# A change to a kernel

A Trainium2 kernel in Tile. Each change is traced through the code before it is run; then its result is given, and at the end why.

## The reference

~~~python
import math
import jax, jax.numpy as jnp
from jax import lax
import numpy as np
D_MODEL = 1024
BATCH = 1
SEQ = 512
DEPTH = 1
CHUNK = 64
LEFT_CHUNKS = 8
BAND = LEFT_CHUNKS + 1
N_HEADS = 16
HEAD_DIM = 64
D_ATTN = N_HEADS * HEAD_DIM
MAX_REL = 128
D_RNN = D_MODEL
N_RG_BLOCKS = 16
RG_BLOCK = D_RNN // N_RG_BLOCKS
CONV_W = 4
RG_C = 8.0
D_FF = ((8 * D_MODEL // 3 + 255) // 256) * 256
IN_COLS = 3 * D_ATTN + 2 * D_RNN + 2 * D_MODEL
EPS = 1e-6
NEG_INF = -1e30
kernel_name = "hybrid_chunked_attn_rglru_gated_block"
def rmsnorm(x, g):
    xf = x.astype(jnp.float32)
    var = jnp.mean(xf * xf, axis=-1, keepdims=True)
    return (xf * lax.rsqrt(var + EPS) * g.astype(jnp.float32)).astype(x.dtype)
def rel_bias_band(table):
    i = jnp.arange(CHUNK)[:, None]
    m = jnp.arange(BAND * CHUNK)[None, :]
    dist = i - m + LEFT_CHUNKS * CHUNK
    idx = jnp.clip(dist, -MAX_REL, MAX_REL) + MAX_REL
    return table[:, idx]
def chunked_band_attention(q, k, v, rel_table):
    B, S, _ = q.shape
    nc = S // CHUNK
    q = q.reshape(B, nc, CHUNK, N_HEADS, HEAD_DIM)
    k = k.reshape(B, nc, CHUNK, N_HEADS, HEAD_DIM)
    v = v.reshape(B, nc, CHUNK, N_HEADS, HEAD_DIM)
    pad = jnp.zeros((B, LEFT_CHUNKS, CHUNK, N_HEADS, HEAD_DIM), k.dtype)
    kp = jnp.concatenate([pad, k], axis=1)
    vp = jnp.concatenate([pad, v], axis=1)
    kb = jnp.concatenate([kp[:, j:j + nc] for j in range(BAND)], axis=2)
    vb = jnp.concatenate([vp[:, j:j + nc] for j in range(BAND)], axis=2)
    scale = 1.0 / math.sqrt(HEAD_DIM)
    s = jnp.einsum('bnqhd,bnkhd->bhnqk', q, kb).astype(jnp.float32) * scale
    s = s + rel_bias_band(rel_table).astype(jnp.float32)[None, :, None, :, :]
    key_chunk = jnp.arange(nc)[:, None] - LEFT_CHUNKS + (jnp.arange(BAND * CHUNK)[None, :] // CHUNK)
    valid = key_chunk >= 0
    s = jnp.where(valid[None, None, :, None, :], s, NEG_INF)
    p = jax.nn.softmax(s, axis=-1).astype(v.dtype)
    o = jnp.einsum('bhnqk,bnkhd->bnqhd', p, vb)
    return o.reshape(B, S, D_ATTN)
def causal_depthwise_conv(x, w, b):
    S = x.shape[1]
    xp = jnp.pad(x, ((0, 0), (CONV_W - 1, 0), (0, 0)))
    y = sum(xp[:, j:j + S] * w[j] for j in range(CONV_W))
    return y + b
def rg_lru(x, w_r, b_r, w_i, b_i, lam):
    B, S, D = x.shape
    xb = x.reshape(B, S, N_RG_BLOCKS, RG_BLOCK)
    r = jax.nn.sigmoid(jnp.einsum('bsnd,nde->bsne', xb, w_r).reshape(B, S, D) + b_r)
    i = jax.nn.sigmoid(jnp.einsum('bsnd,nde->bsne', xb, w_i).reshape(B, S, D) + b_i)
    log_a = -RG_C * r.astype(jnp.float32) * jax.nn.softplus(-lam.astype(jnp.float32))
    a = jnp.exp(log_a)
    mult = jnp.sqrt(-jnp.expm1(2.0 * log_a))
    bx = mult * (i * x).astype(jnp.float32)
    def combine(left, right):
        a1, b1 = left
        a2, b2 = right
        return a1 * a2, a2 * b1 + b2
    _, h = lax.associative_scan(combine, (a, bx), axis=1)
    return h.astype(x.dtype)
def setup_inputs(seed: int = 0) -> dict:
    key = jax.random.key(seed)
    ks = jax.random.split(key, 20)
    L = DEPTH
    def nrm(k, shape, fan_in):
        return jax.random.normal(k, shape, jnp.float32) * (fan_in ** -0.5)
    x = jax.random.normal(ks[0], (BATCH, SEQ, D_MODEL), jnp.float32)
    norm_mix_g = 1.0 + 0.05 * jax.random.normal(ks[1], (L, D_MODEL), jnp.float32)
    w_in = nrm(ks[2], (L, D_MODEL, IN_COLS), D_MODEL)
    b_merge = 0.01 * jax.random.normal(ks[3], (L, 2 * D_MODEL), jnp.float32)
    rel_table = 0.5 * jax.random.normal(ks[4], (L, N_HEADS, 2 * MAX_REL + 1), jnp.float32)
    w_attn_out = nrm(ks[5], (L, D_ATTN, D_MODEL), D_ATTN)
    conv_w = nrm(ks[6], (L, CONV_W, D_RNN), CONV_W)
    conv_b = 0.01 * jax.random.normal(ks[7], (L, D_RNN), jnp.float32)
    w_rg_r = nrm(ks[8], (L, N_RG_BLOCKS, RG_BLOCK, RG_BLOCK), RG_BLOCK)
    b_rg_r = 0.01 * jax.random.normal(ks[9], (L, D_RNN), jnp.float32)
    w_rg_i = nrm(ks[10], (L, N_RG_BLOCKS, RG_BLOCK, RG_BLOCK), RG_BLOCK)
    b_rg_i = 0.01 * jax.random.normal(ks[11], (L, D_RNN), jnp.float32)
    u = jax.random.uniform(ks[12], (L, D_RNN), jnp.float32, 0.9, 0.999)
    a0 = u ** (1.0 / RG_C)
    rg_lambda = jnp.log(a0) - jnp.log1p(-a0)
    w_rnn_out = nrm(ks[13], (L, D_RNN, D_MODEL), D_RNN)
    w_o = nrm(ks[14], (L, D_MODEL, D_MODEL), D_MODEL)
    norm_ffn_g = 1.0 + 0.05 * jax.random.normal(ks[15], (L, D_MODEL), jnp.float32)
    w_ffn_in = nrm(ks[16], (L, D_MODEL, 2 * D_FF), D_MODEL)
    w_ffn_out = nrm(ks[17], (L, D_FF, D_MODEL), D_FF)
    final_norm_g = 1.0 + 0.05 * jax.random.normal(ks[18], (D_MODEL,), jnp.float32)
    return {"x": x, "norm_mix_g": norm_mix_g, "w_in": w_in, "b_merge": b_merge,
            "rel_table": rel_table, "w_attn_out": w_attn_out, "conv_w": conv_w,
            "conv_b": conv_b, "w_rg_r": w_rg_r, "b_rg_r": b_rg_r, "w_rg_i": w_rg_i,
            "b_rg_i": b_rg_i, "rg_lambda": rg_lambda, "w_rnn_out": w_rnn_out, "w_o": w_o,
            "norm_ffn_g": norm_ffn_g, "w_ffn_in": w_ffn_in, "w_ffn_out": w_ffn_out,
            "final_norm_g": final_norm_g}
def reference(x, norm_mix_g, w_in, b_merge, rel_table, w_attn_out, conv_w, conv_b,
              w_rg_r, b_rg_r, w_rg_i, b_rg_i, rg_lambda, w_rnn_out, w_o,
              norm_ffn_g, w_ffn_in, w_ffn_out, final_norm_g):
    h = x
    splits = [D_ATTN, 2 * D_ATTN, 3 * D_ATTN, 3 * D_ATTN + D_RNN,
              3 * D_ATTN + 2 * D_RNN, 3 * D_ATTN + 2 * D_RNN + D_MODEL]
    for l in range(DEPTH):
        xn = rmsnorm(h, norm_mix_g[l])
        u = jnp.einsum('bsd,de->bse', xn, w_in[l])
        q, k, v, xr, gr, ga, gb = jnp.split(u, splits, axis=-1)
        ya = chunked_band_attention(q, k, v, rel_table[l]) @ w_attn_out[l]
        xc = causal_depthwise_conv(xr, conv_w[l], conv_b[l])
        hr = rg_lru(xc, w_rg_r[l], b_rg_r[l], w_rg_i[l], b_rg_i[l], rg_lambda[l])
        yb = (hr * jax.nn.gelu(gr)) @ w_rnn_out[l]
        gates = jax.nn.sigmoid(jnp.concatenate([ga, gb], axis=-1) + b_merge[l])
        g_a, g_b = jnp.split(gates, 2, axis=-1)
        h = h + (g_a * ya + g_b * yb) @ w_o[l]
        hn = rmsnorm(h, norm_ffn_g[l])
        gu = hn @ w_ffn_in[l]
        g, up = jnp.split(gu, 2, axis=-1)
        h = h + (jax.nn.silu(g) * up) @ w_ffn_out[l]
    return rmsnorm(h, final_norm_g)
_drawn_inputs = setup_inputs
def setup_inputs(seed=0):
    import zlib
    import numpy as np
    out = dict(_drawn_inputs(seed))
    spreads = {}
    factors = {'norm_mix_g': 2.9,
     'b_merge': 25.827,
     'conv_b': 3.199,
     'b_rg_r': 38.212,
     'b_rg_i': 34.542,
     'norm_ffn_g': 4.39}
    for name, (base, spread) in spreads.items():
        noise = np.random.default_rng([zlib.crc32(name.encode()), seed]).standard_normal(out[name].shape)
        drawn = base * np.exp(spread * noise) if base else spread * noise
        out[name] = __import__('jax').numpy.asarray(drawn.astype(out[name].dtype))
    for name, factor in factors.items():
        out[name] = (out[name] * factor).astype(out[name].dtype)
    return out
~~~

## The kernel

This version passes the check below. Parts that the changes do not touch are left out, as marked.

~~~python
from contextlib import ExitStack
import concourse.bass as bass
import concourse.tile as tile
from concourse import mybir
from concourse._compat import with_exitstack
from concourse.masks import make_identity
F32 = mybir.dt.float32
F32R = mybir.dt.float32r
AF = mybir.ActivationFunctionType
ALU = mybir.AluOpType
PSUM = bass.MemoryType.PSUM
P = 128
D = 1024
S = 512
# ... lines 15 to 28 left out
CW = 256
# ... lines 30 to 32 left out
def block_kernel(ctx: ExitStack, tc: tile.TileContext, x, norm_mix_g, w_in, b_merge, rel_table,
                 w_attn_out, conv_w, conv_b, w_rg_r, b_rg_r, w_rg_i, b_rg_i, rg_lambda,
                 w_rnn_out, w_o, norm_ffn_g, w_ffn_in, w_ffn_out, final_norm_g, out):
    nc = tc.nc
    pe, dve, act, pool, sp = nc.tensor, nc.vector, nc.scalar, nc.gpsimd, nc.sync
    def pool_of(name, bufs=1, side="left"):
        return tc.tile_pool(name=name, bufs=bufs, side=side, reuse_waits="tile")
    def opened(name, bufs=1, side="left"):
# ... lines 41 to 46 left out
    wp = ctx.enter_context(pool_of("wp", 2))
    tg_ = ctx.enter_context(pool_of("tg", 2))
# ... lines 49 to 56 left out
    def f(ap):
        return ap.bitcast(F32)
# ... lines 59 to 64 left out
    def split(hi, lo, src):
        act.activation(hi, src, AF.Copy)
        dve.tensor_sub(lo, src, f(hi))
    def split_pair(o, src):
        split(o[:, 0], o[:, 1], src)
    def cols(src, col, width=CW):
# ... lines 71 to 73 left out
    def plan(name, *parts, rows=0, kts=KT):
        index[name] = len(chunks)
        chunks.append((name, parts, rows, kts))
# ... lines 77 to 85 left out
    v_kinds = ("w11", "t1", "t2", "w22", "t3", "w21", "t4")
# ... lines 87 to 90 left out
    for kind in v_kinds:
# ... lines 92 to 98 left out
    o_kinds = ("w11", "w21", "t1", "t2", "w22", "t3", "t4")
    for kind in o_kinds:
        plan(f"o_{kind}")
    f_units = [f"f{w}{n}" for n in range(3) for w in "gu"]
    f_first = ("w11", "w21", "t4", "t1", "t2", "w22", "t3")
    for unit in f_units:
        for kind in f_first if unit == f_units[0] else v_kinds:
            plan(f"{unit}_{kind}")
    plain, paired = list(range(N_PLAIN)), list(range(N_PLAIN, FT // 2))
    def plan_out(cc, i):
        plan(f"fo{cc}_{i}", cols(w_ffn_out, cc * S, S), rows=2 * i * P, kts=2)
    def plan_block(kind, i):
        plan(f"{kind}_{i}", rows=2 * i * P)
# ... lines 112 to 117 left out
    for kind in ("t3b", "t4"):
# ... lines 119 to 123 left out
    whole, every = slice(0, CW), slice(0, S)
    raws = {}
    extra = {}
    def load(name, k):
        _, parts, rows, kts = chunks[index[name]]
        wide = sum(width for *_, width in parts)
        n = min(4 * CW // wide, kts - k)
        at = rows + k * P
        raw = wp.tile([P, n, wide], F32, tag="raw", bufs=3, name=f"raw_{name}_{k}")
        to = 0
        for src, col, width in parts:
            sp.dma_start(out=raw[:, :, to:to + width],
                         in_=src[at:at + n * P, col:col + width].rearrange("(k p) e -> p k e", p=P))
            to += width
        raws[name, k] = raw
    barrier = ["o_w11"]
    spare = [None]
    out_count = [0]
    out_room = [None]
    def out_home(name):
        n = out_count[0] = out_count[0] + 1
        pl, bufs = (wp, 4) if n % 7 in (1, 2, 3, 4) else (out_room[0], 3)
        return pl.tile([P, 2, 2, S], F32R, tag="whl", bufs=bufs, name=f"whl_{name}")
    lows = []
    def high_first(hi, lo, src):
        act.activation(hi, src, AF.Copy)
        lows.append(lambda: dve.tensor_sub(lo, src, f(hi)))
    def low_parts(n=0):
# ... lines 152 to 175 stand in the diff
        if kind == "t4":
            hl = spare[0].tile([P, 2, S], F32R, tag="act", bufs=13, name=f"whl_{name}")
        else:
            hl = out_home(name)
        if kind == "t4":
            if i not in t4_raw:
                raw = wp.tile([P, 2, S], F32, tag="raw", bufs=3, name=f"raw_{name}")
                for n, i_ in enumerate(paired[i - paired[0]:][:2]):
                    sp.dma_start(out=raw[:, n], in_=out_kept[i_][1, :, 0:S])
                    t4_raw[i_] = raw[:, n]
            raw = t4_raw[i]
        else:
            raw = wp.tile([P, 2, S], F32, tag="raw", bufs=3, name=f"raw_{name}")
        if kind == "t12":
            sp.dma_start(out=raw[:], in_=out_kept[i][:, :, S:].rearrange("c p n -> p c n"))
        elif kind == "t3b":
            sp.dma_start(out=raw[:, 0], in_=out_kept[i][0, :, 0:S])
            sp.dma_start(out=raw[:, 1], in_=w_ffn_out[rows + P:rows + 2 * P, S:])
        else:
            low_parts()
            high_first(hl[:, 0], hl[:, 1], raw)
            return lambda part, k, at=every: hl[:, part, at]
        low_parts()
        high_first(hl[:, 0], hl[:, 1], raw[:])
        return lambda part, k, at=every: hl[:, part, k, at]
    v_t1, v_t2 = [], []
    def v_raw(kind, kh, half, u):
        raw = wp.tile([P, 2, S], F32, tag="raw", bufs=3, name=f"raw_v_{kind}_{kh}{half}{u}")
        at = kh * S + u * CW
        for n, gr in enumerate(v_groups[half]):
            sp.dma_start(out=raw[:, :, n * CW:(n + 1) * CW],
                         in_=w_in[at:at + CW, C_V + gr * CW:C_V + (gr + 1) * CW].rearrange("(k p) e -> p k e", p=P))
        return raw[:]
    def v_weight_sums(u):
        b11, b12, b22 = v_raw("t", 0, 0, u), v_raw("t", 0, 1, u), v_raw("t", 1, 1, u)
        t1, t2 = (aw.tile([P, 2, S], F32, tag="v", bufs=4, name=f"v_t{n}_{u}")[:] for n in (1, 2))
        dve.tensor_sub(t1, b12, b11)
        dve.tensor_sub(t2, b22, t1)
        v_t1.append(t1)
        v_t2.append(t2)
    def v_weights(kind):
        hl = [wp.tile([P, 2, 2, S], F32R, tag="whl", bufs=4, name=f"whl_v_{kind}_{u}") for u in range(2)]
        for u in range(2):
            if kind == "t1":
                src = v_t1[u]
            elif kind in ("t2", "t4"):
                src = v_t2[u]
            elif kind == "t3":
                src = v_raw(kind, 0, 0, u)
                tc.keep_in_program_order(dve.tensor_sub(src, v_t2[u], src))
            else:
                src = v_raw(kind, int(kind[1]) - 1, int(kind[2]) - 1, u)
                if kind == "w21":
# ... lines 229 to 233 left out
    def kept_block(dst, w, kh, half, u):
        at = kh * S + u * CW
        sp.dma_start(out=dst, in_={"o": w_o, "f": w_ffn_in}[w][at:at + CW, half * S:half * S + S].rearrange("(k p) e -> p k e", p=P))
    def sums_kept(pl, w, u):
        tiles = [pl.tile([P, 2, S], F32R, tag=f"b{n}", name=f"{w}_b{n}_{u}")[:] for n in range(4)]
        b11, b12, b21, b22 = (f(b) for b in tiles)
        for n, b in enumerate((b11, b12, b21, b22)):
# ... lines 241 to 245 left out
        for n, b in ((1, b12), (2, b22), (3, b11)):
            if (w, n) in kept_sums:
                sp.dma_start(out=kept_sums[w, n][u], in_=b.rearrange("p k e -> p (k e)"))
        for n, hi, lo in ((3, tiles[1], tiles[0]), (4, tiles[3], tiles[2])):
            if (w, n) not in kept_parts:
                continue
            act.activation(hi, f(lo), AF.Copy)
            dve.tensor_sub(lo, f(lo), f(hi))
            for part, o in enumerate((hi, lo)):
                sp.dma_start(out=kept_parts[w, n][u][:, part * D:(part + 1) * D], in_=f(o).rearrange("p k e -> p (k e)"))
    o_room = []
    def kept_weights(w, kind):
        if (w, kind) == ("f", "t4"):
            hl = [[sums_room.tile([P, 2, S], F32R, tag=f"t{1 + u}{part}", bufs=1, name=f"whl_f_t4_{u}{part}") for part in range(2)]
                  for u in range(2)]
            for u in range(2):
                for part in range(2):
                    ins = sp.dma_start(out=f(hl[u][part][:]).rearrange("p k e -> p (k e)"), in_=kept_parts[w, 4][u][:, part * D:(part + 1) * D])
# ... lines 264 to 266 left out
        pl, bufs = (o_room[0], 2) if w == "o" and kind in ("w11", "t2", "t4") else (wp, 4)
        hl = [pl.tile([P, 2, 2, S], F32R, tag="whl", bufs=bufs, name=f"whl_{w}_{kind}_{u}") for u in range(2)]
        for u in range(2):
            if kind[0] == "t" and (w, int(kind[1])) in kept_parts:
                sp.dma_start(out=f(hl[u][:]).rearrange("p a k e -> p (a k e)"), in_=kept_parts[w, int(kind[1])][u])
                continue
            raw = wp.tile([P, 2, S], F32, tag="raw", bufs=3, name=f"raw_{w}_{kind}_{u}")
            if kind[0] == "w":
                kept_block(raw[:], w, int(kind[1]) - 1, int(kind[2]) - 1, u)
            else:
                sp.dma_start(out=raw[:].rearrange("p k e -> p (k e)"), in_=kept_sums[w, int(kind[1])][u])
            split(hl[u][:, 0], hl[u][:, 1], raw[:])
# ... lines 279 to 282 left out
    def f_raw(unit, kind, kh, side, u):
        wide = f_side(unit)
        f_loads[0] += 1
        pl, bufs = (room[0], 1) if f_loads[0] % 4 == 0 and room else (wp, 3)
        raw = pl.tile([P, 2, S], F32, tag="raw", bufs=bufs, name=f"raw_{unit}_{kind}_{kh}{side}{u}")
        at, col = kh * S + u * CW, "gu".index(unit[1]) * DFF + int(unit[2]) * 2 * S + side * wide
        sp.dma_start(out=raw[:, :, 0:wide], in_=w_ffn_in[at:at + CW, col:col + wide].rearrange("(k p) e -> p k e", p=P))
        return raw[:, :, 0:wide]
# ... lines 291 to 293 left out
    def f_weights(unit, kind):
        hl = [wp.tile([P, 2, 2, S], F32R, tag="whl", bufs=4, name=f"whl_{unit}_{kind}_{u}")[:, :, :, 0:f_side(unit)]
              for u in range(2)]
        srcs = []
        for u in range(2):
            if kind in ("t1", "t4"):
                src = f_sums[1 if kind == "t1" else 2, u]
            elif kind == "t2":
                tc.keep_in_program_order(f_sum(unit, 2, u, f_raw(unit, kind, 1, 1, u), f_sums[1, u]))
                src = f_sums[2, u]
            elif kind == "t3":
# ... lines 305 to 308 left out
            if kind == "w11":
                tc.keep_in_program_order(f_sum(unit, 1, u, f_raw(unit, kind, 0, 1, u), src))
            if kind == "w21":
                dve.tensor_sub(f_sums[2, u], src, f_sums[2, u])
            if kind in ("w11", "w21"):
                split(hl[u][:, 0], hl[u][:, 1], src)
            else:
                srcs.append(src)
        for u, src in enumerate(srcs):
            split(hl[u][:, 0], hl[u][:, 1], src)
        return lambda part, k: hl[k // 2][:, part, k % 2]
    def prefetch(n):
        while len(made) < min(n, len(chunks), index.get(barrier[0], len(chunks))):
            name, parts, rows, kts = chunks[len(made)]
            if name[:2] == "v_":
                made.append(v_weights(name[2:]))
                continue
            if name[:2] == "o_" or name[:3] == f_units[0]:
                made.append(kept_weights(name[0], name.split("_")[1]))
                continue
            if name[:3] in f_units:
                made.append(f_weights(*name.split("_")))
                continue
            if not parts:
                made.append(out_sums(name, rows))
                continue
            tiles = []
            wide = sum(width for *_, width in parts)
            step = 4 * CW // wide
            for k in range(0, kts, step):
# ... lines 339 to 341 left out
                elif name[:2] == "fo":
                    hl = out_home(name)
                else:
                    hl = wp.tile([P, 2, n_, wide], F32R, tag="whl", bufs=4, name=f"whl_{name}_{k}")
                if (name, k) not in raws:
                    load(name, k)
                raw = raws.pop((name, k))
                low_parts()
                split(hl[:, 0], hl[:, 1], raw[:])
                tiles.append(hl)
            made.append(lambda part, k, at, tiles=tiles, step=step: tiles[k // step][:, part, k % step, at])
# ... lines 353 to 357 left out
    def project(o, whl, c, xs, lo=0, hi=S):
        n = len(xs)
        for k in range(n):
            at = slice(c * P, (c + 1) * P)
            mm3(o[:, lo:hi], whl(0, k, at), whl(1, k, at),
                xs[k][:, 0, lo:hi], xs[k][:, 1, lo:hi], k == 0, k == n - 1)
    xt = [nm.tile([P, D], F32, name=f"x{t}") for t in range(NT)]
    for t in range(2):
        sp.dma_start(out=xt[t][:], in_=x[t * P:(t + 1) * P, :])
    idle = tg_.tile([P, S], mybir.dt.bfloat16, tag="tg", name="idle")
    dve.memset(idle[:], 0.0)
    busy = ps.tile([P, S], F32, tag="mm", bufs=4, name="busy")
    for _ in range(16):
# ... lines 371 to 381 left out
    for t in range(2, NT):
        sp.dma_start(out=xt[t][:], in_=x[t * P:(t + 1) * P, :])
    load("gr0", 0)
    wrg_raw = nm.tile([P, 8, 2, 64], F32, name="wrg_raw")
    for n, w in enumerate((w_rg_r, w_rg_i)):
        pairs = w.rearrange("(t two) d e -> two d t e", two=2)
        sp.dma_start(out=wrg_raw[0:64, :, n, :], in_=pairs[0])
        sp.dma_start(out=wrg_raw[64:128, :, 1 - n, :], in_=pairs[1])
    vr = nm.tile([NV, P], F32, name="vr")
    pool.dma_start(out=vr[V_CW:V_CW + 32, :], in_=conv_w.rearrange("w (t p) -> (w t) p", p=P))
    for at, vec, n in ((V_CB, conv_b, 8), (V_BR, b_rg_r, 8), (V_LAM, rg_lambda, 8), (V_BM, b_merge, 16),
                       (V_GF, norm_ffn_g, 8)):
        pool.dma_start(out=vr[at:at + n, :], in_=vec.rearrange("(t p) -> t p", p=P))
    for n in range(2):
        pool.dma_start(out=vr[V_BI:V_BI + 8, (1 - n) * 64:(1 - n) * 64 + 64],
                       in_=b_rg_i.rearrange("(t two p) -> two t p", two=2, p=64)[n])
# ... lines 398 to 405 left out
    def norm_half(pl, src, ssq, g, dst, half, name, whole_of, then=None, between=None, order=(0, 2, 4, 6), banks=None):
        xs = []
        for i in range(2):
            t = 2 * half + i
            rs = rstd(ssq[t], f"{name}{t}")
            xsc = pl.tile([P, D], F32, tag="xs", bufs=2, name=f"xs_{name}{t}")
            dve.tensor_scalar(xsc[:], src[t][:], rs[:, 0:1], None, ALU.mult)
            xs.append(xsc)
        if then:
            act.activation(warm[:], rs[:], then)
        for jp in order:
            if between:
                between(jp)
            pts = (banks(jp) if banks else
                   [ps.tile([P, 256], F32, tag=tag, bufs=2, name=f"pt_{name}{half}_{jp + j}") for j, tag in enumerate("ts")])
# ... lines 421 to 433 left out
    def features(pl, tag, name):
        t = pl.tile([P, KT, 2, S], F32R, tag=tag, name=name)
# ... lines 436 to 480 left out
    low, high = slice(0, S), slice(S, D)
    def junk_of(pl, tag, bufs, name):
        return pl.tile([P, D], F32, tag=tag, bufs=bufs, name=f"junk_{name}")
# ... lines 484 to 499 left out
    def scaled_rows(half, i, xs, rs, at, eng=None):
# ... lines 501 to 527 left out
    def chunk_in_parts(name):
        tiles = [wp.tile([P, 2, 4, CW], F32R, tag="whl", bufs=4, name=f"whl_{name}_{k}") for k in (0, 4)]
        def part(k, n, eng):
            if (name, k - k % 4) not in raws:
                load(name, k - k % 4)
            at = slice(k % 4, k % 4 + n)
            hi, lo, src = tiles[k // 4][:, 0, at], tiles[k // 4][:, 1, at], raws[name, k - k % 4][:, at]
            act.activation(hi, src, AF.Copy)
            eng.tensor_sub(lo, src, f(hi))
            if at.stop == 4:
                raws.pop((name, k - k % 4))
        made.append(lambda part_, k, at: tiles[k // 4][:, part_, k % 4, at])
        return part
    first = {}
    def first_half(name, ks):
# ... lines 543 to 545 left out
        for k in ks:
            for c in range(2):
                at = slice(c * P, (c + 1) * P)
# ... lines 549 to 552 left out
    def gate_weights():
        raw = wrg_raw[:].rearrange("p t a e -> p t (a e)")
        act.activation(wrg[:, 0], raw, AF.Copy)
        pool.tensor_sub(wrg[:, 1], raw, f(wrg[:, 0]))
    with tc.manual_schedule(engines={mybir.EngineType.Activation, mybir.EngineType.DVE, mybir.EngineType.Pool}):
# ... lines 558 to 592 left out
    def bias_tile(h):
# ... lines 594 to 596 left out
        sp.dma_start(out=b[:], in_=band)
# ... lines 598 to 601 left out
    ob_stack, obp = opened("ob", 1)
# ... lines 603 to 633 left out
    def rnn_gate_products(j, xch, tag):
        pos = [ps.tile([P, S], F32, tag=tag, bufs=4 if tag == "mm" else 2, name=f"rg{j}_{n}") for n in range(2)]
        for n, (wp_, xp) in enumerate(((0, 0), (1, 0), (0, 1))):
            for po, rows in zip(pos, (slice(0, HD), slice(HD, P))):
                ins = pe.matmul(po[:], wrg[rows, wp_, j], xch[rows, xp], start=n == 0, stop=n == 2)
# ... lines 639 to 641 left out
    def rnn_gates(j, xc, pos, g):
        gates = []
        for n in range(2):
            gt = rw.tile([P, S], F32, tag=f"gt{n}", bufs=(2, 3)[n], name=f"gt{j}_{n}")
            for blk, po in enumerate(pos):
# ... lines 647 to 649 left out
            gates.append(gt)
        tr, ti = gates
        if j % 2 == 0:
            u_pairs.append(rw.tile([P, 2, S], F32, tag="u", bufs=2, name=f"u{j}"))
# ... lines 654 to 662 left out
    def rnn_scan(j, u, a, ti, g):
# ... lines 664 to 666 left out
        if j % 2 == 0:
            rnn_pairs.append(rnp.tile([P, 2, 2, S], F32R, tag="big", bufs=4, name=f"rnn{j}"))
# ... lines 669 to 675 left out
    def gates_of(j):
        pos = [rnn_gate_products(j + c, conv[j + c][1], ("s", "mm")[c]) for c in range(2)]
        for c in range(2):
            xc, _, g = conv.pop(j + c)
            held.append(rnn_gates(j + c, xc, pos[c], g))
        act.activation(u_pairs[-1][:], u_pairs[-1][:], AF.Sqrt, scale=-1.0)
        while held:
            rnn.append(rnn_scan(*held.pop(0)))
# ... lines 684 to 705 left out
    with tc.manual_schedule(engines={mybir.EngineType.Activation, mybir.EngineType.DVE}):
        po = [tile_of("xr0", c, ahead=0) for c in range(2)]
        xc = [conv_in(0, po[0])]
        conv_taps(0, po[0], xc[0])
        prefetch(index["ga0"] + 1)
        xc.append(conv_in(1, po[1]))
        xch = [conv_out(0, xc[0])]
        conv_taps(1, po[1], xc[1])
        po = [tile_of("gr0", c, ahead=0) for c in range(2)]
        g = [gelu_in(0, po[0])]
        xch.append(conv_out(1, xc[1]))
        g.append(gelu_in(1, po[1]))
        prefetch(index["gb0"] + 1)
        for c in range(2):
            gelu_out(g[c], po[c])
            conv[c] = xc[c], xch[c], g[c]
    for j in range(0, KT, 2):
        if j:
            for c in range(2):
                conv[j + c] = rnn_conv(j + c, tile_of(f"xr{j}", c, ahead=2))
        for c in range(2):
            if j:
                po = tile_of(f"gr{j}", c, "t")
                conv[j + c] += (rnn_gelu(j + c, po),)
        if j:
            gates_of(j)
        for w in range(j // 4, 2):
            for c in range(2):
                gate(w, j + c)
            if j == w == 0:
# ... lines 736 to 742 stand in the diff
    def blocks(ap):
        return ap.rearrange("p (b i) -> p b i", i=P)
    def backwards(ap):
        return blocks(ap)[:, :, ::-1]
    def halves(e):
        own, other = slice(e * HD, e * HD + HD), slice(HD - e * HD, 2 * HD - e * HD)
        return own, other
    qk = {}
    def qk_pool(pr):
        return aw if pr % 2 else qkp
    def q_tile(pr):
        po = mm_tile(f"po_q{pr}")
        project(po, weights(f"qk{pr}"), 0, xnT)
        q = qk_pool(pr).tile([P, 2, S], F32R, tag="qk", bufs=3, name=f"q{pr}")
        for e in range(2):
            own, other = halves(e)
            src = backwards(po[own, :])
            act.activation(blocks(q[own, e]), src, AF.Copy, scale=0.125)
            dve.scalar_tensor_tensor(blocks(q[other, e]), src, 0.125, blocks(f(q[own, e])), ALU.mult, ALU.subtract)
        qk[pr] = [q]
    def k_tile(pr):
        po = mm_tile(f"po_k{pr}")
        project(po, weights(f"qk{pr}"), 1, xnT)
        kh = qk_pool(pr).tile([P, 2, S], F32R, tag="qk", bufs=3, name=f"kh{pr}")
        kl = qk_pool(pr).tile([P, 2, S], F32R, tag="qk", bufs=3, name=f"kl{pr}")
        for e in range(2):
            own, other = halves(e)
            act.activation(kh[own, e], po[own, :], AF.Copy)
            dve.tensor_sub(kl[own, e], po[own, :], f(kh[own, e]))
            act.activation(kh[other, e], po[own, :], AF.Copy)
# ... lines 773 to 780 stand in the diff
    rw2_stack.close()
    rw_stack.close()
    aw2_stack, aw2 = opened("aw2", 2)
    aw_stack, aw = opened("aw", 2, "right")
    vs = {}
    def x_block(half, kh, part):
        return xn_all[:, 4 * kh:4 * kh + 4, part, half * 256:half * 256 + 256]
    def x_sums():
        s, s3 = (zp.tile([P, 4, 256], F32, tag="late", bufs=2, name=f"v_s{n}")[:] for n in (1, 3))
        out = {}
        def parted(key, src):
            pl, tag = (aw, "v") if key == "s4" else (aw2, "pt")
            hi, lo = (pl.tile([P, 4, 256], F32R, tag=tag, bufs=4, name=f"v_{key}{n}") for n in "hl")
            split(hi[:], lo[:], src)
            out[key] = hi, lo
        def chain(dst, first_, *rest):
            (op, one, two) = first_
            tc.keep_in_program_order(op(dst, one, two))
            for op, one in rest:
                op(dst, dst, one)
        add, sub = dve.tensor_add, dve.tensor_sub
        chain(s, (add, x_block(1, 0, 0), x_block(1, 1, 0)), (add, x_block(1, 0, 1)), (add, x_block(1, 1, 1)))
        parted("s1", s)
        chain(s, (sub, s, x_block(0, 0, 0)), (sub, x_block(0, 0, 1)))
        parted("s2", s)
        chain(s3, (sub, x_block(0, 0, 0), x_block(1, 0, 0)), (add, x_block(0, 0, 1)), (sub, x_block(1, 0, 1)))
        chain(s, (sub, x_block(0, 1, 0), s), (add, x_block(0, 1, 1)))
        return out, parted, s, s3
    def v_pairs(gr, half):
        if gr in v_groups[0]:
            o = aw.tile([P, 2, S], F32R, tag="v", bufs=4, name=f"v{gr}_{half}")[:]
        elif gr == v_groups[1][0]:
# ... lines 813 to 818 left out
    def v_all(sums):
# ... lines 820 to 822 left out
        def product(banks, kind, rows, start):
            w = weights(f"v_{kind}")
            for a in range(2):
                for k in range(4):
                    if isinstance(rows, str):
                        hi, lo = (o[:, k, a * P:(a + 1) * P] for o in out[rows])
                    else:
                        hi, lo = (x_block(*rows, part)[:, k, a * P:(a + 1) * P] for part in range(2))
                    mm3(banks[a][:], hi, lo, w(0, k), w(1, k), start and k == 0, k == 3, parts=True)
# ... lines 832 to 834 left out
        def given(half, side, src):
            for a in range(2):
                for n, gr in enumerate(v_groups[side]):
                    v = vs[gr][2 * half + a]
                    split(v[:, :, 0::3], v[:, :, 1:3], src(a)[:, n * CW:(n + 1) * CW].rearrange("p (a b d) -> p a b d", a=2, b=2))
# ... lines 840 to 845 left out
        product(x_, "w11", (0, 0), True)
        keeps = [rnp.tile([P, 2, 2, S], F32, tag="big", bufs=4, name=f"v_keep{n}") for n in range(2)]
        v_big.append(rnp.tile([P, 2, 2, S], F32R, tag="big", bufs=4, name="v_big"))
        x1, x2, z1 = keeps[0][:, 0], keeps[0][:, 1], keeps[1][:, 0]
        keep(x1, x_)
        product(z_, "t1", "s1", True)
        keep(z1, z_)
        parted("s4", s)
        product(x_, "t2", "s2", False)
        keep(x2, x_)
        parted("s3", s3)
        product(z_, "w22", "s4", False)
# ... lines 858 to 860 left out
        product(y_, "w21", (0, 1), True)
        summed(x1, y_, 0, 0)
        product(x_, "t4", (1, 1), False)
# ... lines 864 to 894 left out
    def transposed(h, prob):
        pp = [aw2.tile([P, 2, S], F32R, tag="pt", bufs=4, name=f"pp{h}_{i}") for i in range(3)]
        for i, kbs in enumerate(((0,), (1,), (2, 3))):
# ... lines 898 to 904 left out
        return pp
    aT = []
    aT_pairs = []
    oacc = []
    def weigh(h, pp):
        pr, e = divmod(h, 2)
        own, other = halves(e)
        if e == 0:
            oacc.append(tg_.tile([P, S], F32, tag="tg", name=f"oacc{pr}"))
        acc = oacc[pr]
        po = mm_tile(f"o{h}")
        for kb in range(NT):
            i, lo, n = ((0, 0, 512), (1, 0, 384), (2, 0, 256), (2, 256, 128))[kb]
            st = vs[pr // 2][kb][:, pr % 2, 2 * e:2 * e + 2].rearrange("p a d -> p (a d)")
            for part in range(2):
                pe.matmul(po[:, S - n:S], st, pp[i][:, part, lo:lo + n], start=kb == 0 and part == 0, stop=kb == NT - 1 and part == 1)
        act.activation(acc[own, :], po[other, :], AF.Copy)
        dve.tensor_add(acc[own, :], po[own, :], acc[own, :])
        if e == 1:
            if pr % 2 == 0:
                aT_pairs.append(rnp.tile([P, 2, 2, S], F32R, tag="big", bufs=4, name=f"aT{pr}"))
            o = aT_pairs[-1][:, pr % 2]
            split(blocks(o[:, 0]), blocks(o[:, 1]), backwards(acc[:]))
            aT.append(o)
    def fill(h):
        if h >= 12:
            if h % 2 == 0:
# ... lines 932 to 942 stand in the diff
    probs = {}
    for j in range(KT):
        if j in (4, 6):
            probs[j // 2 - 2] = scores(j // 2 - 2)
        po = mm_tile(f"po_yb{j}")
        project(po, weights(f"yb{j - j % 2}"), j % 2, rnn)
        if j in (3, 5):
            v_weight_sums(j // 2 - 1)
        dve.scalar_tensor_tensor(zB[j], zB[j], 1.0, po[:], ALU.add, ALU.mult)
    with tc.manual_schedule(engines={mybir.EngineType.PE}):
        v_all(sums)
        for h in range(HEADS):
            pp = transposed(h, probs.pop(h))
            fill(h)
# ... lines 957 to 963 stand in the diff
    ow_stack, owp = opened("ow")
    barrier[0] = "fo0_3"
    m_all, mT = features(xnp, "xn", "mT")
    ms_all, msT = features(msp, "ms", "ms")
    o_room.append(owp)
    low_, high_ = slice(0, 256), slice(256, S)
    for j in range(KT):
        py = mm_tile(f"po_ya{j}")
        project(py, weights(f"ya{j - j % 2}", 2 if j >= 4 else 1), j % 2, aT)
        dve.scalar_tensor_tensor(ta[j], ta[j], 1.0, py[:], ALU.add, ALU.mult)
        dve.tensor_add(ta[j], ta[j], zB[j])
        at = low_ if j < 4 else every
        split(mT[j][:, 0, at], mT[j][:, 1, at], ta[j][:, at])
        if j < 4:
            s3 = tg_.tile([P, 256], F32, tag="tg", name=f"ms3_{j}")
            dve.tensor_sub(s3[:], ta[j][:, low_], ta[j][:, high_])
            split(msT[j][:, 0, high_], msT[j][:, 1, high_], s3[:])
        else:
            i = j - 4
            dve.tensor_add(ta[j][:, high_], ta[i][:, high_], ta[j][:, high_])
            dve.tensor_sub(ta[i][:, low_], ta[j][:, high_], ta[i][:, low_])
# ... lines 985 to 991 stand in the diff
    hp = ctx.enter_context(pool_of("h", 1, "right"))
    sums_room = ctx.enter_context(pool_of("sums", 1, "right"))
    hn_stack, hnp = opened("hnT", 1, "right")
    ht = [hp.tile([P, D], F32, name=f"h{t}") for t in range(NT)]
    for t in range(NT):
        act.dma_start(out=ht[t][:], in_=x[t * P:(t + 1) * P, :])
    x32_stack, x32p = opened("x32", 1, "right")
    bl = {(kh, half): hnp.tile([P, 2, 4, 256], F32R, name=f"hn{kh}{half}") for kh, half in ((0, 0), (1, 0), (1, 1))}
    x32 = [x32p.tile([P, 2, S], F32, name=f"x32_{i}") for i in range(4)]
    def f_at(k, half):
        return x32[k // 2][:, k % 2, half * 256:half * 256 + 256]
    def hn_at(k, part, half):
        return bl[k // 4, half][:, part, k % 4] if (k // 4, half) in bl else None
    hsq = []
    m_rows = {"x11": (m_all, 0, 0), "x12": (m_all, 1, 0), "x21": (m_all, 0, 1), "x22": (m_all, 1, 1),
              "s1": (ms_all, 1, 1), "s2": (ms_all, 0, 0), "s3": (ms_all, 0, 1), "s4": (ms_all, 1, 0)}
    q2 = [cp.tile([P, 2], F32, name=f"hsq2_{t}") for t in range(NT)]
    def o_product(banks, kind, rows, start):
        w = weights(f"o_{kind}", 2)
        src, kh, half = m_rows[rows]
        for a in range(2):
            toks = slice(half * 256 + a * P, half * 256 + (a + 1) * P)
            for k in range(4):
                mm3(banks[a][:], src[:, 4 * kh + k, 0, toks], src[:, 4 * kh + k, 1, toks], w(0, k), w(1, k),
                    start and k == 0, k == 3, parts=True)
    def o_add(banks, half, cc, last=False):
        for a in range(2):
# ... lines 1019 to 1023 left out
            if last:
                junk = tg_.tile([P, S], F32, tag="tg", name=f"hj{t}_{cc}")
                act.activation(junk[:], hs, AF.Square, accum_out=q2[t][:, cc:cc + 1])
    def o_rows(half):
        for a in range(2):
# ... lines 1029 to 1031 left out
            hsq.append(q[:])
    ox, oz = ([mm_tile(f"o_{n}{a}") for a in range(2)] for n in "xz")
    oy = [mm_tile(f"o_y{a}", "t") for a in range(2)]
    def o_last_rows(jp):
        if jp == 4:
            o_product(ox, "t4", "x22", False)
# ... lines 1038 to 1040 left out
    in_order.enter_context(tc.manual_schedule(engines={mybir.EngineType.PE}))
    o_product(ox, "w11", "x11", True)
    o_add(ox, 0, 0)
    o_product(oy, "w21", "x12", True)
    o_add(oy, 0, 0, True)
    o_product(oz, "t1", "s1", True)
    o_add(oz, 1, 1)
    tc.keep_in_program_order(act.activation(warm[:], eps_t[:], AF.Sqrt))
    o_product(ox, "t2", "s2", False)
    o_add(ox, 0, 1)
    o_product(oz, "w22", "s4", False)
# ... lines 1052 to 1068 left out
    f_rows = {"w11": (0, 0), "w21": (1, 0), "t4": (1, 1), "t1": "s1", "t2": "s2", "w22": "s4", "t3": "s3"}
    def f_product(banks, unit, kind, start, ahead=1, of=(0, 1), ks=range(4)):
        w = weights(f"{unit}_{kind}", ahead)
        rows = f_rows[kind]
        src = bt[rows] if isinstance(rows, str) else bl[rows]
        for a in of:
            at = slice(a * P, (a + 1) * P)
            for k in ks:
                mm3(banks[a], src[:, 0, k, at], src[:, 1, k, at], w(0, k), w(1, k), start and k == 0, k == 3, parts=True)
    def f_banks(unit, name, tag="mm"):
        return [mm_tile(f"{unit}_{name}{a}", tag)[:, 0:f_side(unit)] for a in range(2)]
    def f_keep(pl, unit, name, **kw):
        t = pl.tile([P, 2, S], F32, name=f"keep_{unit}_{name}", **kw)
# ... lines 1082 to 1085 left out
    def gated(unit, half, side, banks, keep=None):
        for a in range(2):
            o = sg[2 * half + a, side]
            if unit[1] == "g":
# ... lines 1090 to 1092 left out
                if unit == f_units[0] and half == side == a == 0:
                    tc.keep_in_program_order(ins)
            else:
                if keep:
                    dve.tensor_add(keep[a], banks[a], keep[a])
                (pool if keep and (unit != f_units[-1] or side) else dve).tensor_mul(o, o, keep[a] if keep else banks[a])
# ... lines 1099 to 1107 left out
    def turn(n=2):
        for _ in range(min(n, len(turns))):
            turns.pop(0)()
# ... lines 1111 to 1117 left out
    def first_products(jp):
        n = (4, 6, 0, 2).index(jp)
        if n:
            f_product(fy, "fg0", "w21", True, of=((n - 1) // 2,), ks=((0, 1), (2, 3))[(n - 1) % 2])
    def turned_in(jp):
        return fz if jp in (6, 2) else [mm_tile(f"pt_ffn1_{jp + j}", "s") for j in range(2)]
    f_product(fx, "fg0", "w11", True)
    kept(x1, fx)
    norm_half(x32p, ht, hsq, gf, hn_at, 1, "ffn", f_at, None, first_products, (4, 6, 0, 2), turned_in)
    f_product(fy, "fg0", "w21", True, of=(1,), ks=(2, 3))
# ... lines 1128 to 1140 left out
    f_product(fz, "fg0", "t4", True)
    kept(y4, fz)
    x_sum("s2", dve.tensor_sub, lambda i: own_half("s1", i), lambda i: of_x(0, 0, i))
    x_sum("s4", dve.tensor_sub, lambda i: of_x(1, 0, i), lambda i: own_half("s2", i))
    x_sum("s3", dve.tensor_sub, lambda i: of_x(0, 0, i), lambda i: of_x(0, 1, i))
    x32_stack.close()
    sc_stack, sc = opened("sc", 3, "right")
    room.append(sc)
    fz = f_banks("fg0", "t", "t")
    f_product(fz, "fg0", "t1", True)
    kept(z1, fz)
    f_product(fx, "fg0", "t2", False)
    kept(x2, fx)
    f_product(fz, "fg0", "w22", False)
    gated("fg0", 0, 1, fz, x2)
    f_product(fx, "fg0", "t3", False)
    gated("fg0", 1, 1, fx, z1)
    gated("fg0", 1, 0, fx, y4)
    actT = {}
    def split_act(i):
        o = act2[i]
        if i == 0:
            hi = acp.tile([P, 2, S], F32R, tag="act", bufs=13, name=f"act_hi{i}")
        else:
            hi = sums_room.tile([P, 2, S], F32R, tag=("t10", "t11", "t20", "t21")[i - 1], bufs=1, name=f"act_hi{i}")
        lo = acp.tile([P, 2, S], F32R, tag="act", bufs=13, name=f"act_lo{i}")
        act.activation(hi[:], o[:], AF.Copy)
# ... lines 1168 to 1173 stand in the diff
            sg = {(t, side): sc.tile([P, S], F32, tag="sg", bufs=8, name=f"sg{n}_{t}{side}")[:, 0:f_side(unit)]
                  for t in range(NT) for side in range(2)}
            fx = f_banks(unit, "x")
            fz = f_banks(unit, "z")
        else:
            fz = f_banks(unit, "z")
            fx = f_banks(unit, "x")
        if last:
            for i in range(8, FT // 2):
                act_tile(i)
# ... lines 1184 to 1200 stand in the diff
        f_product(fx, unit, "t3", False)
        gated(unit, 1, 1, fx, z1)
# ... lines 1203 to 1210 stand in the diff
    in_order.close()
    osq = [cp.tile([P, 4], F32, name=f"osq{t}") for t in range(NT)]
    left, right_ = {}, {}
    spare_tags = ["t10", "t11", "t20", "t21"][N_PLAIN - 1:]
    ohp = []
    def pair_tile(i, name):
        if spare_tags:
            return sums_room.tile([P, 2, 2, 256], F32R, tag=spare_tags.pop(), bufs=1, name=f"{name}{i}")
        return ohp[0].tile([P, 2, 2, 256], F32R, tag="act", bufs=PAIR_TILES, name=f"{name}{i}")
    def a_first(i):
        o, left[i] = act2[i], pair_tile(i, "left")
        split(left[i][:, :, 0], left[i][:, :, 1], o[:, :, 0:256])
    def a_sums(i):
        o, right_[i] = act2[i], pair_tile(i, "right")
        s = tg_.tile([P, 2, 256], F32, tag="tg", name=f"s_{i}")
        a11, a12, a21, a22 = (o[:, c, t * 256:t * 256 + 256] for t in range(2) for c in range(2))
        dve.tensor_add(s[:, 1], a21, a22)
        dve.tensor_sub(s[:, 0], s[:, 1], a11)
        dve.tensor_sub(a11, a11, a21)
        dve.tensor_sub(a12, a12, s[:, 0])
        split(right_[i][:, :, 0], right_[i][:, :, 1], s[:])
    def a_second(i):
        split(left[i][:, :, 0], left[i][:, :, 1], act2[i][:, :, 0:256])
    def a_last(i):
        split(right_[i][:, 0, 0], right_[i][:, 0, 1], act2[i][:, 1, 256:])
    def out_pair(o, t, i, w, start=False, at=every):
        for c in range(2):
            toks = slice(t * P, (t + 1) * P)
            mm3(o, actT[2 * i + c][0][:, toks], actT[2 * i + c][1][:, toks], w(0, c, at), w(1, c, at),
                start and c == 0, False, parts=True)
    def out_block(o, lhs, which, a, w, k, start, at=every):
        toks = slice(a * P, (a + 1) * P)
        mm3(o, lhs[:, which, 0, toks], lhs[:, which, 1, toks], w(0, k, at), w(1, k, at), start, False, parts=True)
    def h_add(cc, t, po, at=every):
        hs = ht[t][:, cc * S + at.start:cc * S + at.stop]
        dve.tensor_add(hs, po, hs)
    def h_sum(cc, t, po, i, at=every):
        hs = ht[t][:, cc * S + at.start:cc * S + at.stop]
        dve.tensor_add(hs, po, hs)
        junk = tg_.tile([P, S], F32, tag="tg", name=f"oj{t}_{i}")
        act.activation(junk[:, at], hs, AF.Square, accum_out=osq[t][:, i:i + 1])
    scaled = {}
    def h_scale(cc, t, at=every):
        if t not in scaled:
            scaled[t] = ohp[0].tile([P, D], F32, tag="act", bufs=PAIR_TILES, name=f"hg{t}")
        n = slice(cc * S + at.start, cc * S + at.stop)
        dve.tensor_mul(scaled[t][:, n], ht[t][:, n], g_fin[:, n])
    parts = {}
    def out_norm(t, i):
        part = cp.tile([P, 1], F32, tag="part", bufs=5, name=f"part{t}_{i}")
        dve.tensor_scalar(part[:], osq[t][:, i:i + 1], 1.0 / D, parts[t][:, 0:1] if i else EPS, ALU.mult, ALU.add)
        parts[t] = part
    def h_norm(t, i):
        o = scaled[t]
        sd = cp.tile([P, 1], F32, tag="sd", bufs=4, name=f"osd{t}")
        act.activation(sd[:], osq[t][:, i:i + 1], AF.Sqrt, bias=parts[t][:], scale=1.0 / D)
        rs = cp.tile([P, 1], F32, tag="rs", bufs=4, name=f"ors{t}")
        dve.reciprocal(rs[:], sd[:])
        act.activation(o[:, 0:384], o[:, 0:384], AF.Copy, scale=rs[:, 0:1])
        dve.tensor_scalar(o[:, 384:], o[:, 384:], rs[:, 0:1], None, ALU.mult)
        sp.dma_start(out=out[t * P:(t + 1) * P, 384:], in_=o[:, 384:])
        act.dma_start(out=out[t * P:(t + 1) * P, 0:384], in_=o[:, 0:384])
    def bank(tag, name):
        return ps.tile([P, S], F32, tag=tag, bufs=4 if tag == "mm" else 2, name=name)
# ... lines 1275 to 1281 stand in the diff
        for i in plain:
            w = weights(f"fo0_{i}", 3)
            for t in range(NT):
                out_pair(po[t][:], t, i, w, i == 0)
            if i + 2 in plain:
                split_act(i + 2)
            if i == 0:
                turn(3)
                sc_stack.close()
                bt_stack.close()
                hn_stack.close()
                ohp.append(ctx.enter_context(pool_of("act_hi", 1, "right")))
                out_room[0] = ctx.enter_context(pool_of("out", 1, "right"))
                barrier[0] = None
            else:
                for _ in range(2):
                    spread(firsts, 1)
                    spread(sums, 1)
                spread(firsts, 1)
        pq = [bank("s", f"p_out{a}") for a in range(2)]
        last_pairs = paired[-3:]
        def two_sided(one, two, then=None):
            held_ = []
            for n, i in enumerate(paired):
                one(n, i)
                if i in last_pairs:
                    held_.append(lambda n=n, i=i: two(n, i))
                else:
                    two(n, i)
# ... lines 1311 to 1359 left out
        if plain[:-2]:
            h_add(1, 3, po[3][:, CW:S], slice(CW, S))
# ... lines 1362 to 1390 left out
        pieces = [*((t, every) for t in range(3)), (3, slice(0, CW)), (3, slice(CW, S))]
        last = bank("t", "po_last")
        for n, (t, at) in enumerate(pieces):
            o = po[t][:, at] if n < 4 else last[:, 0:CW]
# ... lines 1395 to 1408 left out
_INS = ["x", "norm_mix_g", "w_in", "b_merge", "rel_table", "w_attn_out", "conv_w", "conv_b", "w_rg_r", "b_rg_r",
        "w_rg_i", "b_rg_i", "rg_lambda", "w_rnn_out", "w_o", "norm_ffn_g", "w_ffn_in", "w_ffn_out", "final_norm_g"]
def kernel(**inputs):
# ... lines 1412 to 1416 left out
    for name in _INS:
# ... lines 1418 to 1421 left out
        args.append(nc.dram_tensor(f"in_{name}_dram", a.shape, mybir.dt.from_np(a.dtype), kind="ExternalInput").ap())
    args.append(nc.dram_tensor("out_0_dram", (S, D), F32, kind="ExternalOutput").ap())
# ... lines 1424 to 1427 left out
~~~

## The check

Each version is built for the chip and then run in the instruction-level simulator with its race detector on. The run must end, and the outputs must be finite and agree with the reference within bounds. A version can fail by a data race, a semaphore race, a deadlock, NaN or inf, wrong values, a read of memory that it has not written, or a refusal by the build. The simulator fills memory that was never written with NaN and refuses most reads of bytes that still belong to an earlier tile. Tile gives a tile its slot at its first write; tiles of one tag take their slots in the order in which the code first writes them, while other ready work may be reordered; a deadlock over slots is found when the kernel is built. The race detector takes semaphore waits and drains, with what follows from them, as order. Queue order serves between TensorE's matmuls and transposes, except in the row-tile case below; on another engine it does not order a compute instruction's write after an earlier compute instruction's read, whatever the distance. It also counts as data races, when nothing orders them, two engines on one PSUM bank and 32-partition quadrant, reads included; two matmuls from different row tiles of one tiling mode into one bank and quadrant; and two Pool instructions in which different Q7 cores both read or both write the same 16 partitions, the cores being counted from each operand's start partition. A wait on an engine's compute instruction covers its earlier compute instructions. Most reads of SBUF or PSUM bytes last written under another tensor's name are refused, padding included.

## Change 1, to the kernel above

~~~diff
--- before.py
+++ after.py
@@ -152,24 +152,32 @@
         while len(lows) > n:
             lows.pop(0)()
     out_kept = {i: dr.tile([2, P, D], F32, name=f"out_t{i}") for i in paired}
-    out_raw, t4_raw = {}, {}
+    out_raw, t4_raw = [], {}
     to_keep = list(paired)
-    def out_blocks(pl=None, tags=("raw", "raw"), bufs=3):
-        i = to_keep.pop(0)
-        out_raw[i] = [(pl or wp).tile([P, 2, S], F32R, tag=tag, bufs=bufs, name=f"raw_out{i}_{n}")[:] for n, tag in enumerate(tags)]
-        out_raw[i] = [f(raw) for raw in out_raw[i]]
-        for n, raw in enumerate(out_raw[i]):
-            at = (2 * i + n) * P
-            sp.dma_start(out=raw, in_=w_ffn_out[at:at + P, :].rearrange("p (c n) -> p c n", c=2))
+    def out_blocks(tiles, i, at=every):
+        for n, raw in enumerate(tiles):
+            rows = (2 * i + n) * P
+            sp.dma_start(out=raw, in_=w_ffn_out[rows:rows + P, :].rearrange("p (c n) -> p c n", c=2)[:, :, at])
+        out_raw.append((tiles, i, at))
     def out_sums_kept():
-        i = next(iter(out_raw))
-        one, two = out_raw.pop(i)
+        (one, two), i, at = out_raw.pop(0)
         tc.keep_in_program_order(dve.tensor_sub(one[:, 1], one[:, 1], one[:, 0]))
         dve.tensor_sub(two[:, 1], two[:, 1], one[:, 1])
         dve.tensor_sub(one[:, 0], two[:, 1], one[:, 0])
         dve.tensor_sub(two[:, 0], two[:, 0], two[:, 1])
         for n, raw in enumerate((one, two)):
-            sp.dma_start(out=out_kept[i][n], in_=raw.rearrange("p c n -> p (c n)"))
+            sp.dma_start(out=out_kept[i][n].rearrange("p (c n) -> p c n", c=2)[:, :, at], in_=raw)
+    halves_left = []
+    def out_half():
+        if out_raw:
+            out_sums_kept()
+        elif halves_left or to_keep:
+            if not halves_left:
+                i = to_keep.pop(0)
+                halves_left.extend((i, slice(lo, lo + CW)) for lo in (0, CW))
+            i, at = halves_left.pop(0)
+            tiles = [tg_.tile([P, 2, CW], F32, tag="tg", name=f"half_out{i}_{at.start}_{n}")[:] for n in range(2)]
+            out_blocks(tiles, i, at)
     def out_sums(name, rows):
         kind, i = name.split("_")
         i = int(i)
@@ -736,7 +744,7 @@
                 gates_of(j)
         if j in (0, 2):
             for tags in (("b0", "b1"), ("b2", "b3"))[j > 0:]:
-                out_blocks(obp, tags, 1)
+                out_blocks([f(obp.tile([P, 2, S], F32R, tag=tag, name=f"{tag}_out{j}")[:]) for tag in tags], to_keep.pop(0))
                 out_sums_kept()
         if j:
             sums_kept(obp, "oof"[j // 2 - 1], (0, 1, 0)[j // 2 - 1])
@@ -773,8 +781,6 @@
             pool.tensor_copy(kl[other, e], kl[own, e])
         qk[pr] += [kh, kl]
     q_tile(0)
-    out_blocks(obp, ("b2", "b3"), 1)
-    out_sums_kept()
     k_tile(0)
     sums_kept(obp, "f", 1)
     ob_stack.close()
@@ -932,11 +938,6 @@
                 z_tiles("a", (h - 8,))
             return gate(0, h - 8)
         (k_tile if h % 2 else q_tile)(2 + h // 2)
-    def kept_at(n, where):
-        if n in where and out_raw:
-            out_sums_kept()
-        if n + 1 in where and to_keep:
-            out_blocks()
     q_tile(1)
     k_tile(1)
     sums = x_sums()
@@ -957,7 +958,6 @@
             if h + 2 < HEADS:
                 probs[h + 2] = scores(h + 2)
             weigh(h, pp)
-            kept_at(h, (1, 9, 11, 13))
     aw2_stack.close()
     aw_stack.close()
     ms_stack, msp = opened("ms")
@@ -985,7 +985,6 @@
             dve.tensor_sub(ta[j][:, low_], ta[j][:, low_], ta[i][:, low_])
             split_pair(msT[j], ta[j])
             split(msT[i][:, 0, low_], msT[i][:, 1, low_], ta[i][:, low_])
-        kept_at(j, ())
     z_stack.close()
     qk_stack.close()
     rnn_stack.close()
@@ -1168,6 +1167,9 @@
         (dve if i > 2 else pool).tensor_sub(lo[:], o[:], f(hi[:]))
         for c in range(2):
             actT[2 * i + c] = (hi[:, c], lo[:, c])
+    def spare_work(kind):
+        if unit in f_units[1:5] and kind in ("t1", "t2", "w21", "t4"):
+            out_half()
     for unit in f_units[1:]:
         n, last = int(unit[2]), unit == f_units[-1]
         if unit[1] == "g":
@@ -1184,17 +1186,21 @@
         x1, x2, z1 = (f_keep(sc, unit, n_, tag="keep", bufs=3) for n_ in ("x1", "x2", "z1"))
         f_product(fx, unit, "w11", True)
         kept(x1, fx)
+        spare_work("w11")
         turn()
         f_product(fz, unit, "t1", True)
         kept(z1, fz)
+        spare_work("t1")
         turn()
         f_product(fx, unit, "t2", False)
         kept(x2, fx)
+        spare_work("t2")
         turn()
         if last:
             split_act(0)
         f_product(fz, unit, "w22", False)
         gated(unit, 0, 1, fz, x2)
+        spare_work("w22")
         turn()
         if last:
             split_act(1)
@@ -1203,8 +1209,10 @@
         fy = f_banks(unit, "y", "t")
         f_product(fy, unit, "w21", True)
         gated(unit, 0, 0, fy, x1)
+        spare_work("w21")
         f_product(fx, unit, "t4", False, 2 if last else 1)
         gated(unit, 1, 0, fx)
+        spare_work("t4")
         if unit[1] == "u":
             turns += turns_of(n, sg)
     turn(3)
@@ -1275,7 +1283,7 @@
     def spread(todo, n):
         for _ in range(min(n, len(todo))):
             todo.pop(0)()
-    with tc.manual_schedule(engines={mybir.EngineType.PE, mybir.EngineType.DVE}):
+    with tc.manual_schedule(engines={mybir.EngineType.PE, mybir.EngineType.DVE, mybir.EngineType.Activation}):
         po = [bank("mm", f"po_out0_{t}") for t in range(NT)]
         firsts = [lambda i=i: a_first(i) for i in paired]
         sums = [lambda i=i: a_sums(i) for i in paired]
~~~

### Trace

1. The hunks in order.
 - Hunk 1: `out_raw` becomes a list of `(tiles, i, at)`. `out_blocks` takes ready tiles. `out_sums_kept` stores one column range `at`. New `out_half` takes two `tg` tiles of [P, 2, CW].
 - Hunk 2: tags b0..b3 of `obp`, with the tiles now made at the call.
 - Hunk 3: one block after `q_tile(0)` is removed.
 - Hunks 4 to 6: `kept_at` and its calls are removed, and with them some use of `raw` slots.
 - Hunks 7 to 9: `spare_work`, called after products of each later FFN unit.
 - Hunk 10: Activation joins the manual schedule of the output section.

2. Slices of `out_blocks`. `w_ffn_out[rows:rows + P, :]` viewed as "p (c n)" with c=2 is [128, 2, 512]. With `at` = 0:256 or 256:512 it is [128, 2, 256], the shape of the `tg` tile. With `every` it is [128, 2, 512], the shape of the `obp` tile. The name `rows` is local and starts at (2i+n)·128, as before.

3. Arithmetic of `out_sums_kept`. The four subtractions combine c=0 and c=1 of the two row blocks element by element in n, so cutting n into halves changes no value. The store target is `out_kept[i][n]` [128, 1024], viewed the same way and cut by `at`: columns 0:256 with 512:768, then 256:512 with 768:1024. Together the two halves fill all 1024 columns. `raw` is [128, 2, 256], equal to the target.

4. Queue order of list and dictionary. Is the pair popped the pair loaded? In hunk 2 each `out_blocks` is followed at once by `out_sums_kept`. In `out_half`, a non-empty `out_raw` goes to the sums first, so at most one entry is ever pending. The pairing holds.

5. Hunk 2 trips. j=0: the slice `[False:]` gives (b0,b1) and (b2,b3), two pairs. j=2: `[True:]` gives (b2,b3), one pair. That makes three pairs. `obp` was opened with 1 buffer, so leaving out `bufs` matches the old 1. The tiles stay F32R [P, 2, S] seen through `f`, as `sums_kept` has them. Names differ by j and tag.

6. How many pairs must be kept? FT is 2816/128 = 22, so FT//2 = 11 and `paired` runs from N_PLAIN to 10. The old code offered 3+1+4 = 8 chances, the last ones guarded by `to_keep`. The new code offers 3 plus the halves. `f_units[1:5]` is fu0, fg1, fu1, fg2. Each unit has four accepted kinds (t1, t2, w21, t4), which makes 16 calls: 8 loads and 8 sums, hence 4 pairs. Total: 7.

7. Is 7 enough? It is if N_PLAIN is 4. The definition is among the left-out lines. `barrier[0] = "fo0_3"` acts only if a chunk fo0_3 exists. `split_act` indexes four tags by i-1, with `spare_tags` taking the rest from N_PLAIN-1. `out_room[0]` is None until the i == 0 pass. Plain 0..3 therefore fits, and gives 7 paired blocks, 4 to 10. With N_PLAIN 3, `out_kept[10]` would stay unwritten, and the barrier would name no cc=0 plain chunk. The printed lines favour 7.

8. Trips of `out_half`. fu0: at t1, `halves_left` is filled with (7, 0:256) and (7, 256:512) and the first is loaded; at t2 its sums; at w21 the second is loaded; at t4 its sums. A middle trip, fu1, does the same for i=9. In fg2, t1/t2 serve (10, 0:256) and w21/t4 serve (10, 256:512). Nothing is pending at the end. The w11 and w22 calls do nothing. `unit` in `spare_work` is the loop variable of the enclosing function, set before each call.

9. Are the kept sums read before they are written? The readers are `out_sums` chunks of kinds t12, t3b and t4. Prefetch stops at fo0_3 until `barrier[0] = None`, inside the output section. All sums are traced by the end of fg2, before fu2. The DRAM tile accesses carry their dependencies.

10. Slots of tag `tg`, two of them. [P, 2, 256] F32 is 2048 bytes, the same as [P, S] F32, so there is no growth. Each load takes both slots until its two stores finish. Does another `tg` tile fall between load and sums? From t1 to t2 lie `kept`, `turn()` and one product; from w21 to t4 lie a product and `gated`. The printed parts of `gated` and `f_keep` take no `tg`; the body of `turns_of` is left out. Even such a tile would have to feed work that must come ahead of the sums to make a cycle; only PE is in manual order there, besides the `tc.keep_in_program_order` on the first subtraction and on those in `f_weights`. Earlier `tg` tiles (`hj`) are finished with by then. Later ones (`s_{i}`, `oj`) follow the last store.

11. `tc.keep_in_program_order` on the first subtraction: it waits for the load of its own tile, which waits for a `tg` slot freed by a store of the previous half, all earlier in the program. No cycle. The stores and loads on SP each depend only on earlier work. The subtractions have SBUF inputs, all starting at partition 0, legal for the Vector engine.

12. The removed waits. The block after `q_tile(0)` used b2,b3 just before `sums_kept(obp, "f", 1)`; its loss leaves one fewer predecessor on those slots. The `kept_at` tiles only held `raw` slots. Nothing else reads them, and no `kept_at` call remains in printed lines.

13. Hunk 10. Program order on Activation can close a cycle where a tile whose first write is on Activation needs a slot whose last user stands later. `whl`: indices 1 to 4 of 7 in `wp` (4), the rest in `out` (3); at ahead 3 a slot of `wp` that is taken again held a chunk already multiplied. `left`/`right`: first written by `split` in order, and the second writing is to the same tile.

14. The `act` tag with 13 slots. The t4 weights start with `high_first`, an Activation write, while its `tensor_sub` on DVE is put off until `low_parts`. If a slot came free only through Activation work between those two positions, or through work that waits for it, the new order would block. DVE was already ordered, so the slot had to be free by the deferred subtraction; that short gap is exposed, and so is later Activation work that needs no DVE work behind the subtraction. With plain 4, slots come free from act2[3] on and from the plain parts. The schedule of t4 chunks is left out, and no printed line puts the release into the gap.

15. Output tail: `h_norm` does Sqrt, a scale and an `act.dma_start`, each depending on earlier instructions only. Each `oj` junk takes `tg` after the `s_{i}` traced before it have been split. `turn(3)` and `split_act(2)` stand in dependency order.

16. Weighing. The count of 7 pairs matches 3 plus 16/2/2, and the half columns cover each block. The riskiest new access is the read of `out_kept[10]`; what closes it is the t4 call of fg2 under `unit in f_units[1:5]`, together with the barrier. What remains open is a slot cycle from Activation order. The forecast is a pass, with deadlock the most likely way to be wrong.

Verdict before the run: it passes the check (chance of passing: 70 in 100).

### Result

The version produced NaN or inf.

~~~text
NonfiniteError: out_t10_99 has 131072 nan elements, 100%
~~~

## Trying a fix

`out_t10` is `out_kept[10]`, and 131072 = 2·128·512 fits the t12 load of `out_kept[i][:, :, S:]`; 100% means that nothing had filled what was read. Step 7 weighed this case but took `paired` for seven blocks. The old code could keep 3 + 1 + 4 = 8 blocks and passed; the new code keeps 3 + 16/4 = 7. A missing block therefore means eight blocks, 3 to 10, so N_PLAIN is 3. The `obp` calls keep 3 to 5, `out_half` keeps 6 to 9, and 10 stays in `to_keep`. The removal after `q_tile(0)` set this off: `spare_work` has room only for the four `kept_at` blocks. A repair must keep one more block. Refilling b2, b3 there uses existing slots at a position already proven, and adds no `tg` traffic in the last unit.

~~~diff
--- before.py
+++ after.py
@@ -782,4 +782,6 @@
         qk[pr] += [kh, kl]
     q_tile(0)
+    out_blocks([f(obp.tile([P, 2, S], F32R, tag=tag, name=f"{tag}_outq")[:]) for tag in ("b2", "b3")], to_keep.pop(0))
+    out_sums_kept()
     k_tile(0)
     sums_kept(obp, "f", 1)
~~~

The restored call keeps block 6, so the sixteen `out_half` calls keep 7, 8, 9 and 10, each in two halves, and `to_keep` ends empty before the t12 loads. Tags, shapes and position are those of the passing kernel, so the space total stays. The first failing run was built and reached the output section, which speaks against a slot deadlock. What remains is a fault later in the output section that the NaN hid, or a race from the new Activation order. Chance of passing: 90 in 100.

The patched version passed the check.

The run confirms that one more stored pair is enough with the rest of the change in place; the patched version was not run on a chip. The patch cures the fault. It gives up hunk 3: block 6 is again combined after `q_tile(0)` and not between products of the FFN units. Four more `out_half` calls, through the kinds or the slice in `spare_work`, were another place, untried. The hunks were not tested singly.

## Why change 1 failed

The rule that decides is the check's: the simulator fills memory that was never written with NaN, which the read of this DRAM tile met; the missing store comes from the code. Before the change, eight chances, the last four of them guarded, matched the eight pairs, and nothing printed asserts that `to_keep` ends empty, so `out_half` merely stops being called. A chip would be harmed: block 10's combined weights never reach that DRAM tile, so its products would use whatever was there.

The trace in hindsight. Step 7 went wrong: "Plain 0..3 therefore fits, and gives 7 paired blocks". It chose the constant that made the new supply enough. Step 6 had already counted 8 chances in the old code and did not ask why a change should drop one. The guards in `kept_at` allow excess chances, so 8 was no proof, but it was the strongest printed sign of eight pairs.

The support in step 7 is unsound. `index.get(barrier[0], len(chunks))` has a default, so `"fo0_3"` need not be a planned chunk. The tags in `split_act` and `spare_tags`, sliced from `N_PLAIN - 1`, fit three plain pairs as well as four.

Steps 8, 9, 14 and 16 inherit the error: in the failing version the FFN units keep 6 to 9, not 7 to 10, and step 14 argues its slots "With plain 4". Step 9's "Prefetch stops at fo0_3" is also unsupported, since with three plain pairs no printed line plans a chunk of that name. Step 9 checked that stores precede reads, but not that each read has a store. The slot cycle from Activation order, left open in step 16, lies in lines that the patched version keeps, and it passed.

To carry over. When a change moves work that drains a list in guarded steps, count the steps before and after; if the new total is lower and the list's length is not printed, treat the old total as the likely need and look for the reader of the last item.
